# A change to a kernel

A Trainium2 kernel in Tile. Each change is traced through the code before it is run; then its result is given, and at the end why.

## The inputs

From the reference program:

~~~python
D_MODEL = 1024
BATCH = 1
SEQ = 1024
DEPTH = 1
CHUNK = 64
MLSTM_HEADS = 8
MLSTM_HEAD_DIM = D_MODEL // MLSTM_HEADS
MLSTM_WIDTH = MLSTM_HEADS * MLSTM_HEAD_DIM
MLSTM_CONV = 4
GATE_SOFT_CAP = 15.0
HGRN_HEADS = 8
HGRN_EXPAND = D_MODEL // HGRN_HEADS
HGRN_HEAD_DIM = D_MODEL // HGRN_HEADS
HGRN_KEY_WIDTH = HGRN_HEADS * HGRN_EXPAND
HGRN_WIDTH = HGRN_HEADS * HGRN_HEAD_DIM
HGRN_BLOCK = 16
D_FF = 2816
FFN_CONV = 3
RMS_EPS = 1e-6
NEG_BIG = -1e30
PROJ_COLS = (2 * MLSTM_WIDTH, MLSTM_WIDTH, MLSTM_WIDTH, MLSTM_HEADS, MLSTM_HEADS,
             HGRN_KEY_WIDTH, HGRN_KEY_WIDTH, HGRN_WIDTH, HGRN_WIDTH, D_MODEL, D_MODEL)
PROJ_WIDTH = sum(PROJ_COLS)
OFF_MLSTM_F = 4 * MLSTM_WIDTH + MLSTM_HEADS
kernel_name = 'hybrid_mlstm_hgrn2_convffn_adaln'
_first_inputs = setup_inputs
_narrow_inputs = setup_inputs
~~~

The reference program's inputs, by name, type and shape:

~~~text
x: float32 [1, 1024, 1024]
c: float32 [1, 1024]
ada_w: float32 [1, 1024, 6144]
ada_b: float32 [1, 6144]
mix_norm_w: float32 [1, 1024]
in_w: float32 [1, 1024, 10256]
in_b: float32 [1, 10256]
mlstm_conv_w: float32 [1, 4, 2048]
mlstm_conv_b: float32 [1, 2048]
mlstm_norm_w: float32 [1, 1024]
hgrn_lower_bounds: float32 [1, 1024]
hgrn_norm_w: float32 [1, 1024]
out_w: float32 [1, 1024, 1024]
ffn_norm_w: float32 [1, 1024]
ffn_up_w: float32 [1, 1024, 5632]
ffn_conv_w: float32 [1, 3, 5632]
ffn_conv_b: float32 [1, 5632]
ffn_down_w: float32 [1, 2816, 1024]
final_norm_w: float32 [1024]
~~~

## The kernel

This version passes the check below. Parts that the changes do not touch are left out, as marked.

~~~python
import heapq
from contextlib import ExitStack
import concourse.bass as bass
import concourse.tile as tile
from concourse import mybir
from concourse._compat import with_exitstack
F32 = mybir.dt.float32
F32R = mybir.dt.float32r
U8 = mybir.dt.uint8
AF = mybir.ActivationFunctionType
OP = mybir.AluOpType
P = 128
D = 1024
S = 1024
NT = S // P
KD = D // P
NH = 8
DFF = 2816
NF = DFF // P
EPS = 1e-6
CAP = 15.0
NEG = -1e30
OFF_Q, OFF_K, OFF_V, OFF_O, OFF_I = 0, 1024, 2048, 3072, 4096
OFF_HQ, OFF_HF, OFF_HV, OFF_HG, OFF_GA, OFF_GB = 4112, 5136, 6160, 7184, 8208, 9232
PW = 10256
RING = 4
RAW = 4
NJ = NF // 2
WIDE = 1056
MPACE = 3
APACE = 12
FPACE = 5
HPACE = 4
HLEAD = 6
FR0 = 1
AT1 = 5
AT = 6
LO = 4
DN0 = 150
DNPACE = 90
FR = 14
DEFER = 6
H2 = (1, 4, 5, 3)
PAIRS = (0, 4, 1, 2, 5, 3, 6, 7)
KSCALE = float(P) ** -0.5
def bcast_row(ap, off, n):
    return bass.AP(tensor=ap.tensor, offset=ap.offset + off, ap=[[0, P], [1, n]])
def rows_of(ap, off, n):
    return bass.AP(tensor=ap.tensor, offset=ap.offset + off, ap=[[P, n], [1, P]])
@with_exitstack
def trunk(ctx, tc, x, c, ada_w, ada_b, mix_norm_w, in_w, in_b, mlstm_conv_w, mlstm_conv_b,
# ... lines 52 to 54 left out
    PE, ACT, DVE, POOL, SP = nc.tensor, nc.scalar, nc.vector, nc.gpsimd, nc.sync
    PSUM = bass.MemoryType.PSUM
    ctx.enter_context(tc.manual_schedule())
    consts = ctx.enter_context(tc.tile_pool(name="consts", bufs=1))
    hpool = ctx.enter_context(tc.tile_pool(name="hpool", bufs=1))
    wpool = ctx.enter_context(tc.tile_pool(name="wpool", bufs=RING))
    small = ctx.enter_context(tc.tile_pool(name="small", bufs=2))
    vso = ctx.enter_context(tc.tile_pool(name="vso", bufs=1))
    vv = ctx.enter_context(tc.tile_pool(name="vv", bufs=1))
    mm = ctx.enter_context(tc.tile_pool(name="mm", bufs=4, space=PSUM))
    sd = ctx.enter_context(tc.tile_pool(name="sd", bufs=4, space=PSUM))
    mix = ExitStack()
    gt = mix.enter_context(tc.tile_pool(name="gt", bufs=1, side="right"))
    ev = mix.enter_context(tc.tile_pool(name="ev", bufs=2, side="right"))
    pw = mix.enter_context(tc.tile_pool(name="pw", bufs=1, side="right"))
# ... lines 70 to 77 left out
    def mm_bank():
        return mm.tile([P, 512], F32, name="mmb")
    def sd_bank():
        return sd.tile([P, 512], F32, name="sdb")
    clock = {"slot": 0, "seq": 0}
    tasks = []
    def spawn(gen, delay=0):
        clock["seq"] += 1
        heapq.heappush(tasks, (clock["slot"] + delay, clock["seq"], gen))
    def step():
        due, _, gen = heapq.heappop(tasks)
        clock["slot"] = max(clock["slot"], due)
        w = next(gen, None)
        if w is not None:
            spawn(gen, w)
    def tick():
        clock["slot"] += 1
        while tasks and tasks[0][0] <= clock["slot"]:
            step()
    def force(cond):
        while not cond():
            step()
    def later(delay, fn, *a):
        def g():
            fn(*a)
            return
            yield
        spawn(g(), delay)
    def run(gen):
        for _ in gen:
            tick()
    ident = consts.tile([P, P], F32, name="ident")
    ones = consts.tile([P, P], F32, name="ones")
    nhalf = consts.tile([P, 32], F32, name="nhalf")
    negm = gt.tile([P, P], F32, name="negm")
    lmask = gt.tile([P, 64 + 3 * 192], U8, name="lmask")
    POOL.memset(ident, 0.0)
    POOL.affine_select(out=ident, in_=ident, compare_op=OP.not_equal, fill=1.0, base=0,
                       pattern=[[-1, P]], channel_multiplier=1)
    POOL.memset(ones, 1.0)
    POOL.memset(nhalf, -0.5)
    def load_rows(q, r, parts):
        o = 0
        for ap, off, k in parts:
            q.dma_start(out=r[o:o + k, :], in_=rows_of(ap, off, k))
            o += k
        return o
    def rows_to_cols(dst, r, n):
        ps = sd_bank()
        PE.transpose(ps[:, :n], r[:n, :], ident[:n, :n])
        DVE.tensor_copy(dst, ps[:, :n])
    def rstd_into(dst, ms, scale):
        n = dst.shape[-1]
        DVE.tensor_scalar(dst, ms, scale, EPS, op0=OP.mult, op1=OP.add)
        POOL.tensor_tensor(out=dst, in0=dst, in1=nhalf[:, :n], op=OP.pow)
    hi_T = hpool.tile([P, KD, S], F32R, name="hiT")
    lo_T = hpool.tile([P, KD, S], F32R, name="loT")
    class Stream:
        def __init__(self):
            self.items, self.raw, self.parts = [], {}, {}
            self.nload = self.nsplit = 0
            self.wpos = []
        def add(self, srcs, k, n, ready=None):
            self.items.append((srcs, k, n, ready))
            self.wpos.append(len(self.items) - 1)
            return len(self.wpos) - 1
        def load(self):
            i = self.nload
            self.nload += 1
            srcs, k, n, ready = self.items[i]
            if ready is not None:
                force(ready)
            t = wpool.tile([P, WIDE], F32, name="wraw", bufs=RAW)
            v = t[:, :k * n].rearrange("p (k n) -> p k n", k=k)
            for lo, ln, src in srcs:
                SP.dma_start(out=v[:, :, lo:lo + ln], in_=src)
            self.raw[i] = t
        def split(self):
            self.split_hi()()
        def split_hi(self):
# ... lines 158 to 163 left out
            hi = wpool.tile([P, WIDE], F32R, name="whi")
            lo = wpool.tile([P, WIDE], F32R, name="wlo")
# ... lines 166 to 168 left out
            def split_lo(eng=DVE):
                eng.tensor_tensor(out=lo[:, :k * n], in0=t, in1=hi[:, :k * n].bitcast(F32),
                                  op=OP.subtract)
            return split_lo
        def ahead(self, w):
            w = min(w + RING, len(self.wpos) - 1)
            last = self.wpos[w]
            while self.nsplit <= last:
                self.split()
            while self.nload < min(last + 1 + RAW, len(self.items)):
                self.load()
        def after(self, w, delay):
            n = min(w + RING, len(self.wpos) - 1)
            if delay and self.items[self.wpos[n]][1] == KD:
                later(delay, self.ahead, w)
            else:
                self.ahead(w)
        def get(self, w):
            if self.wpos[w] not in self.parts:
                self.ahead(w - RING)
            return self.parts[self.wpos[w]]
    st = Stream()
    def col_src(wm, col, n):
        return wm.rearrange("(k p) n -> p k n", p=P)[:, :, col:col + n]
    def tok_items(wm, col, extra=None):
        r = []
        for j in range(4):
            srcs = [(0, 512, col_src(wm, col, 512)[:, 2 * j:2 * j + 2, :])]
            n = 512
            if extra is not None:
                srcs.append((512, 16, col_src(wm, extra, 16)[:, 2 * j:2 * j + 2, :]))
                n = 528
            r.append(st.add(srcs, 2, n))
        return r
    def feat_item(wm, col):
        return st.add([(0, P, col_src(wm, col, P))], KD, P)
# ... lines 205 to 227 left out
    def feat_half(item, half):
        whi, wlo = st.get(item)
        ps = mm_bank()
        hs = slice(half * 512, half * 512 + 512)
        for k in range(KD):
            for w, a in ((whi, hi_T), (whi, lo_T), (wlo, hi_T)):
                PE.matmul(ps, lhsT=w[:, k, :], rhs=a[:, k, hs],
                          start=(k == 0 and w is whi and a is hi_T),
                          stop=(k == KD - 1 and w is wlo))
            if k < KD - 1:
                yield
        return ps
    def feat_block(item, evac):
        for half in range(2):
            ps = yield from feat_half(item, half)
            if half == 1:
                st.ahead(item)
            evac(half, ps)
            yield
    plan = {}
    modc = consts.tile([P, 16], F32, name="modc")
    cs = consts.tile([P, KD], F32, name="csil")
    def ada_rest():
        def load(i):
            blk, q = divmod(i, 4)
            t = ev.tile([P, 2, 256], F32, name="araw")
            SP.dma_start(out=t, in_=col_src(adaw, 2 * D + blk * 256, 256)[:, 2 * q:2 * q + 2, :])
            return t
        nxt = load(0)
        for blk in range(16):
            a = ev.tile([P, 256], F32, name="adaacc", bufs=1)
# ... lines 259 to 284 left out
    def dn_combine():
        for j in range(NJ):
            r = pw.tile([P, 2, D], F32, name="dnr")
# ... lines 288 to 300 left out
    def combine(eng, o, x, y, op=OP.subtract):
        eng.tensor_tensor(out=o, in0=x, in1=y, op=op)
    def plan_heads(kind, hs):
        for h in hs:
            a, b = (OFF_Q, OFF_K) if kind == "A" else (OFF_HQ, OFF_HF)
            plan[kind, h, 0] = feat_item(inw, a + h * P)
            plan[kind, h, 1] = feat_item(inw, b + h * P)
# ... lines 308 to 320 left out
    bcols = consts.tile([P, 120], F32, name="bcols")
    fcols = consts.tile([P, 176], F32, name="fcols")
    fnc = consts.tile([P, 24], F32, name="fnc")
    cb3 = consts.tile([P, 16], F32, name="cb3")
    lb = consts.tile([P, KD], F32, name="lb")
    olb = consts.tile([P, KD], F32, name="olb")
    nolb = consts.tile([P, KD], F32, name="nolb")
    gmix = consts.tile([P, KD], F32, name="gmix")
    smix = consts.tile([P, 16], F32, name="smix")
    gff = consts.tile([P, KD], F32, name="gff")
    sff = consts.tile([P, KD], F32, name="sff")
    def transposed(src, hf):
        ps = sd_bank()
        for j in range(4):
            PE.transpose(ps[:, j * P:(j + 1) * P], src[:, (hf * 4 + j) * P:(hf * 4 + j + 1) * P], ident)
        return ps.rearrange("p (j t) -> p j t", j=4)
# ... lines 337 to 349 left out
    def modulate_lo(t, d, hfs=(0, 1)):
        ts = slice(t * P, (t + 1) * P)
        for hf in hfs:
            ks = slice(hf * 4, hf * 4 + 4)
            DVE.tensor_tensor(out=lo_T[:, ks, ts], in0=d[:, ks, :], in1=hi_T[:, ks, ts].bitcast(F32),
                              op=OP.subtract)
    def bias_tile(off, extra=None):
        b = ev.tile([P, 528], F32, name="bias")
        ACT.dma_start(out=b[:, :512], in_=bcast_row(in_b, off, 512))
        if extra is not None:
            ACT.dma_start(out=b[:, 512:528], in_=bcast_row(in_b, extra, 16))
        return b
    gpre = gt.tile([P, NT, 16], F32, name="gpre")
    li = gt.tile([P, NT, 8], F32, name="li")
    as_ = gt.tile([P, NT, 8], F32, name="as")
    gs = gt.tile([P, NT, 8], F32, name="gs")
    ebl = gt.tile([P, NT, 8], F32, name="ebl")
    def v_evac(v, bias, first):
        def f(t, ps):
            b3 = bias[:, :512].rearrange("p (h d) -> p h d", h=4)
            if not first:
                DVE.tensor_add(v[:, t, :, 0:P], ps[0].rearrange("p (h d) -> p h d", h=4), b3)
                return
            DVE.tensor_add(v[:, t, 0:2, 0:P], ps[0][:, :256].rearrange("p (h d) -> p h d", h=2),
                           b3[:, 0:2])
            DVE.tensor_add(v[:, t, 2, 0:8], ps[0][:, 256:264], bias[:, 256:264])
            DVE.tensor_add(v[:, t, 2, 8:P], ps[1][:, 0:120], bias[:, 264:384])
            DVE.tensor_add(v[:, t, 3, 0:P], ps[1][:, 120:248], bias[:, 384:512])
            DVE.tensor_add(gpre[:, t, :], ps[1][:, 248:264], bias[:, 512:528])
        return f
    def small_columns():
        r = ev.tile([P, 512], F32, name="ev", bufs=3)
# ... lines 382 to 393 left out
        le = small.tile([P, 32], F32, name="lbt")
# ... lines 395 to 403 left out
        POOL.affine_select(out=negm, in_=negm, compare_op=OP.is_ge, fill=NEG, base=0,
                           pattern=[[1, P]], channel_multiplier=-1)
        yield 4
        def between(v, src, step, dims, lo, width):
            POOL.affine_select(out=v, in_=src, compare_op=OP.is_ge, fill=0.0, base=-lo,
                               pattern=[[-step, dims[0]]] + dims[1], channel_multiplier=1)
            POOL.affine_select(out=v, in_=v, compare_op=OP.is_ge, fill=0.0, base=lo + width - 1,
                               pattern=[[step, dims[0]]] + [[-a, n] for a, n in dims[1]],
                               channel_multiplier=-1)
        mf = ev.tile([P, 512], F32, name="ev", bufs=3)
# ... lines 414 to 416 left out
        for i, m in enumerate((2, 8, 32)):
            yield 2
            nb = P // (4 * m)
            mf = ev.tile([P, 512], F32, name="ev", bufs=3)
# ... lines 421 to 433 left out
        POOL.affine_select(out=triu, in_=ones, compare_op=OP.is_ge, fill=0.0, base=0,
                           pattern=[[1, P]], channel_multiplier=-1)
# ... lines 436 to 438 left out
        DVE.tensor_scalar(u, e, 1.0, None, op0=OP.add)
        ACT.activation(lf, u, AF.Ln)
        DVE.scalar_tensor_tensor(w, u, 1.0, e, op0=OP.subtract, op1=OP.subtract)
# ... lines 442 to 464 left out
    def xload(sp, t, q):
        xt = sp.tile([P, D], F32, name="xt0", bufs=4)
        q.dma_start(out=xt, in_=x2d[t * P:(t + 1) * P, :])
        return xt
    def xsquare(xt, junk):
        s = small.tile([P, 2], F32, name="xss", bufs=4)
        ACT.activation(junk, xt, AF.Square, accum_out=s[:, 0:1])
        return s
    def xT_tile(sp):
        return sp.tile([P, KD, P], F32, name="xT", bufs=3)
    def xscale(xt, s):
        rstd_into(s[:, 1:2], s[:, 0:1], 1.0 / D)
        DVE.tensor_scalar(xt, xt, s[:, 1:2], None, op0=OP.mult)
    with tc.tile_pool(name="start", bufs=1) as sp:
        r0 = sp.tile([P, P], F32, name="r0")
        r1 = sp.tile([P, P], F32, name="r1")
        p1 = sp.tile([P, 32], F32, name="p1")
# ... lines 482 to 484 left out
        big = [vp.tile([P, 2, 2048], F32, name=n) for vp, n in ((vso, "so"), (vv, "v"))]
        slot = lambda k: big[k // 2 % 2][:, k % 2, :]
        acc = sp.tile([P, 2048], F32, name="ada0")
        def ada_load(k):
            SP.dma_start(out=slot(k), in_=adaw[k * P:(k + 1) * P, 0:2048])
# ... lines 490 to 493 left out
        csg = sp.tile([P, KD], F32, name="csg")
# ... lines 495 to 497 left out
        def x_front(t):
            d = xT_tile(sp)
            xscale(xts[t], xsquare(xts[t], d.rearrange("p k t -> p (k t)")))
            dts.append(d)
            pvs.append([transposed(xts[t], hf) for hf in range(2)])
        def ada_cols(q):
            for f in range(4 * q, 4 * q + 4):
                PE.matmul(pms[q % 2][:, f:f + 1], lhsT=acc[:, f * P:(f + 1) * P], rhs=ones[:, 0:1],
                          start=True, stop=True)
# ... lines 507 to 528 left out
        def mix_cols(i):
            ks, fs = slice(i * 4, i * 4 + 4), slice(8 + i * 4, 12 + i * 4)
            DVE.tensor_add(smix[:, ks], pms[i][:, ks], p1[:, 8 + i * 4:12 + i * 4])
            DVE.tensor_add(smix[:, fs], pms[i][:, fs], p1[:, 16 + i * 4:20 + i * 4])
            DVE.scalar_tensor_tensor(gmix[:, ks], smix[:, fs], 1.0, p1[:, ks], op0=OP.add, op1=OP.mult)
        mod0 = lambda i: modulate(0, dts[0], gmix, smix, pvs[0], (DVE, ACT), (i,))
        mix_cols(0)
        mod0(0)
# ... lines 537 to 546 left out
        def late_x(t):
            front = max(FR0, 8 * t - FR)
            at = max(AT1, 8 * t - AT)
            pre = 0 if t < 5 else 8 * t - 34
            yield pre
            xt = xts[t] if t < 4 else xload(sp, t, ACT)
            yield front - pre
            if t > 1:
                xscale(xt, xsquare(xt, acc[:, t % 2 * D:t % 2 * D + D]))
# ... lines 556 to 563 left out
        v_first = vv.tile([P, NT, 4, 129], F32, name="v")
# ... lines 565 to 570 left out
        run(tok_block(plan["A", "v", 0], v_evac(v_first, b1, True), 528,
                      before=lambda t: force(lambda: t in done_x)))
    hds = ExitStack()
    hd = hds.enter_context(tc.tile_pool(name="hd", bufs=1))
    def hdt(shape, tag, dt=F32):
        return hd.tile(shape, dt, name=tag, bufs=2 if tag in ("q", "k") else 1)
    bq = lambda j: bcols[:, j:j + 1]
    convw = lambda tap, j: bcols[:, 48 + tap * 16 + j:49 + tap * 16 + j]
    def conv_head(j, scale, dst):
        pre = hdt([P, 1028], "pre")
        POOL.memset(pre[:, 0:3], 0.0)
        acc = hdt([P, 1028], "acc")
        def work(half):
            hs = slice(half * 512, half * 512 + 512)
            o = half * 512
            for tap in range(3):
                DVE.scalar_tensor_tensor(acc[:, hs], pre[:, o + tap:o + tap + 512], convw(tap, j),
                                         acc[:, hs], op0=OP.mult, op1=OP.add)
                if tap < 2:
                    yield 1
            ACT.activation(dst[:, hs], acc[:, hs], AF.Sigmoid)
            yield 2
            DVE.scalar_tensor_tensor(dst[:, hs], acc[:, hs], scale, dst[:, hs], op0=OP.mult, op1=OP.mult)
        def f(half, ps):
            o = half * 512
            ACT.activation(pre[:, 3 + o:515 + o], ps, AF.Identity, bias=bq(j))
            ACT.activation(acc[:, o:o + 512], ps, AF.Identity, bias=cb3[:, j:j + 1], scale=convw(3, j))
            spawn(work(half), 1)
        return f
    CG = ((0, 1, 2), (3, 4, 5), (6, 7))
    side_done = set()
    def out_mult(so, inited, hl, c0, n, src):
        i = 0
# ... lines 604 to 615 left out
    def mlstm_side(key, prev, hl, h, qx, k, R, prev_fin, inited, ss, den, a):
        while (prev is not None and prev not in side_done) or not (prev_fin is None or prev_fin):
            yield 1
        row = hdt([P, NT, P], "row")
# ... lines 620 to 625 left out
        POOL.tensor_tensor(out=row, in0=row, in1=negm.unsqueeze(1).to_broadcast([P, NT, P]), op=OP.add)
        yield 4
        POOL.tensor_tensor(out=qt, in0=qt, in1=q, op=OP.mult)
# ... lines 629 to 649 left out
        C = k[:, 0:7 * 129].rearrange("p (t d) -> p t d", t=7)
# ... lines 651 to 663 left out
        for cg in CG:
# ... lines 665 to 670 left out
            n = len(cg)
            pv = ps[:, :n * 129].rearrange("p (t d) -> p t d", t=n)
            for i, cc in enumerate(cg):
                ACT.activation(kt[:, cc, :], pv[:, i, 0:P], AF.Square, accum_out=ss[:, hl, cc:cc + 1])
            DVE.tensor_copy(den[:, hl, cg[0]:cg[0] + n], pv[:, :, P])
            out_mult(so, inited, hl, cg[0], n, pv[:, :, 0:P])
            yield MPACE
        head_scale(a[:, hl, :], ss[:, hl, :], den[:, hl, :])
        side_done.add(key)
    def hq_evac(h, qx):
        def f(half, ps):
            d = qx.rearrange("p (t x) -> p t x", t=NT)[:, half * 4:half * 4 + 4, 0:P]
            pv = ps.rearrange("p (t x) -> p t x", t=4)
            ACT.activation(d, pv, AF.Sigmoid, bias=bq(16 + h))
            DVE.scalar_tensor_tensor(d, pv, bq(16 + h), d, op0=OP.add, op1=OP.mult)
        return f
    def hf_evac(h, dst):
        def f(half, ps):
            o = slice(half * 512, half * 512 + 512)
            ACT.activation(dst[:, o], ps, AF.Sigmoid, bias=bq(24 + h))
        return f
    def hgrn_side(key, prev, hl, h, qx, f, R, prev_fin, inited, ss, a):
        yield 1
        while (prev is not None and prev not in side_done) or not (prev_fin is None or prev_fin):
            yield 1
        X = qx.rearrange("p (t x) -> p t x", t=NT)
        Y, Q = X[:, :, 0:P], X[:, :, P:2 * P]
        K = hdt([P, S], "pre")
        f3 = f.rearrange("p (t x) -> p t x", t=NT)
        odd = lambda z: z.rearrange("p t (b two) -> p t b two", two=2)[:, :, :, 1]
        for hf in range(2):
            r = slice(hf * 512, hf * 512 + 512)
# ... lines 703 to 707 left out
        T = hdt([P, S], "row")
# ... lines 709 to 718 left out
        def scores(hf, cols):
            for b in range(2 * hf, 2 * hf + 2):
                ps = sd_bank()
                for i in range(2):
                    cc = 2 * b + i
                    PE.matmul(ps[:, i * 192:i * 192 + 192], lhsT=K[:, cc * P:(cc + 1) * P],
                              rhs=cols(cc), start=True, stop=True)
                yield sc[:, 2 * b:2 * b + 2, :], ps[:, :384].rearrange("p (t x) -> p t x", t=2)
        def select(o, mk, d):
            while len(mk.shape) < len(d.shape):
                mk = mk.unsqueeze(1)
            DVE.copy_predicated(o, mk.to_broadcast(list(d.shape)), d)
        def mul(o, x, y, e=DVE):
            e.tensor_tensor(out=o, in0=x, in1=y, op=OP.mult)
        halves = (slice(0, NT // 2), slice(NT // 2, NT))
        pair = lambda z: z.rearrange("p (t b two) -> p t b two", t=NT, two=2)
        f4, K2 = pair(f), pair(K)
        Y2, Q2 = (z.rearrange("p t (b two) -> p t b two", two=2) for z in (Y, Q))
        t2 = tot[1].rearrange("p (t b) -> p t b", t=NT)
        lanes = []
        for m, lv in ((2, 1), (8, 3), (32, 5)):
            nb = P // (4 * m)
            blocks = lambda z: z.rearrange("p t (b q j) -> p t b q j", q=4, j=m)
            lanes.append((m, nb, tot[lv].rearrange("p (t b q) -> p t b q", t=NT, q=4),
                          tot[lv + 1].rearrange("p (t b q) -> p t b q", t=NT, q=2), blocks(Q), blocks(Y),
                          K.rearrange("p (t b q j) -> p t b q j", t=NT, q=4, j=m),
                          X.rearrange("p t (y b x) -> p t y b x", y=2, x=4 * m)[:, :, :, :, m:]))
        def widen(gi, h):
            m, nb, Tm, T2, Q4, Y4, K4, cols = lanes[gi]
            bc = lambda z: z.unsqueeze(3).to_broadcast([P, NT // 2, nb, m])
            mul(Y4[:, h, :, 1], Q4[:, h, :, 3], bc(Tm[:, h, :, 2]))
            mul(Y4[:, h, :, 2], Q4[:, h, :, 2], bc(Tm[:, h, :, 1]))
            mul(Y4[:, h, :, 3], Y4[:, h, :, 1], bc(Tm[:, h, :, 1]))
        for hf, h in enumerate(halves):
            for o, d in scores(hf, lambda cc: X[:, cc, 0:192]):
                DVE.tensor_mul(o, d[:, :, 0:P], ident.unsqueeze(1).to_broadcast([P, 2, P]))
                select(odd(o), lmask[:, 0:64], d[:, :, P:192])
# ... lines 756 to 760 left out
        for gi, (m, nb, Tm, T2, Q4, Y4, K4, cols) in enumerate(lanes):
            bc = lambda z: z.unsqueeze(3).to_broadcast([P, NT // 2, nb, m])
            mo = 64 + gi * 192
            mk = lmask[:, mo:mo + 96].rearrange("p (b x) -> p b x", b=nb)
# ... lines 765 to 768 left out
            for hf, h in enumerate(halves):
                for o, d in scores(hf, lambda cc: cols[:, cc]):
                    ov = o.rearrange("p t (b x) -> p t b x", b=nb)
                    dy = d[:, :, 0:96].rearrange("p t (b x) -> p t b x", b=nb)
# ... lines 773 to 796 left out
        C = f[:, 0:7 * P].rearrange("p (t d) -> p t d", t=7)
# ... lines 798 to 813 left out
        for b in range(2):
            ps = sd_bank()
            for i in range(4):
# ... lines 817 to 819 left out
                if cc:
                    PE.matmul(o, lhsT=Q[:, cc, :], rhs=C[:, cc - 1, :], start=False, stop=True)
            pv = ps.rearrange("p (t d) -> p t d", t=4)
            for i in range(4):
                cc = 4 * b + i
                ACT.activation(kt[:, cc, :], pv[:, i, :], AF.Square, accum_out=ss[:, hl, cc:cc + 1])
            out_mult(so, inited, hl, 4 * b, 4, pv)
            yield 3
        head_scale(a[:, hl, :], ss[:, hl, :], None)
        side_done.add(key)
    def gate_evac(so, inited, bias, silu):
        def f(t, ps):
            e = ev.tile([P, 512], F32, name="ev", bufs=3)
            DVE.tensor_add(e, ps[0], bias[:, :512])
            g = e
            if silu:
                g = ev.tile([P, 512], F32, name="ev", bufs=3)
# ... lines 837 to 854 left out
    def head_scale(a, ss, den):
        if den is None:
            rstd_into(a, ss, 1.0 / P)
            return
        r = small.tile([P, NT], F32, name="hs_r")
        DVE.tensor_scalar(r, den, -1.0, None, op0=OP.mult)
        DVE.scalar_tensor_tensor(den, den, 1.0, r, op0=OP.max, op1=OP.max)
        DVE.reciprocal(r, den)
        DVE.tensor_mul(ss, ss, r)
        DVE.tensor_mul(ss, ss, r)
        rstd_into(a, ss, 1.0 / P)
        DVE.tensor_mul(a, a, r)
    def split_cols(ps, hf, t):
        ts = slice(t * P, (t + 1) * P)
        pv = ps.rearrange("p (j t) -> p j t", j=4)
        hv = hi_T[:, hf * 4:hf * 4 + 4, ts]
        ACT.activation(hv, pv, AF.Copy)
        DVE.tensor_tensor(out=lo_T[:, hf * 4:hf * 4 + 4, ts], in0=pv, in1=hv.bitcast(F32),
                          op=OP.subtract)
    yt_done = set()
    def gate_row(i, vec, gv, gb):
        SP.dma_start(out=gv, in_=bass.AP(tensor=gate_dram.tensor, offset=gate_dram.offset + i * D,
                                         ap=[[0, P], [1, D]]))
        SP.dma_start(out=gb, in_=bcast_row(ada_b, vec * D, D))
        POOL.tensor_tensor(out=gv, in0=gv, in1=gb, op=OP.add)
        return gv
    def mix_round(g, kind, v, prev_fin):
        A = kind == "A"
        first = A and g == 0
        last = not A and g == 1
        R = {"v": v, "so": None}
        ss = small.tile([P, 4, NT], F32, name="hss")
        den = small.tile([P, 4, NT], F32, name="hden") if A else None
        a = small.tile([P, 4, NT], F32, name="ha")
        inited = set()
        keys = []
        def head(hl):
# ... lines 892 to 894 left out
            if hl >= 2:
                force(lambda: keys[hl - 2] in side_done)
            prev = keys[hl - 1] if hl else None
            qx = hdt([P, 2 * S], "q")
# ... lines 899 to 908 left out
        if not first:
            head(0)
            v = vv.tile([P, NT, 4, 129], F32, name="v")
# ... lines 912 to 914 left out
            run(tok_block(plan[kind, "v", g], v_evac(v, b1, False)))
            force(lambda: prev_fin is None or bool(prev_fin))
            R["v"] = v
        b2 = bias_tile((OFF_O if A else OFF_HG) + g * 512)
        b3 = bias_tile((OFF_GA if A else OFF_GB) + g * 512)
        so = R["so"] = vso.tile([P, NT, 512], F32, name="so")
# ... lines 921 to 926 left out
        nrm = ev.tile([P, 528], F32, name="bias")[:, :512]
        ACT.dma_start(out=nrm, in_=bcast_row(mlstm_norm_w if A else hgrn_norm_w, g * 512, 512))
        head(3)
        gdone = set()
        ybuf, yh = {}, {}
        def fin_load(t):
            rows = slice(t * P, (t + 1) * P)
            if last:
                yb = hdt([P, 2 * S], "q")[:, 0:S] if t % 3 == 2 else hdt([P, S], ("kt", "row")[t % 3])
                SP.dma_start(out=yb[:, :512], in_=y_dram[2][rows, :])
                ybuf[t], yh[t] = yb, yb[:, 512:1024]
            else:
                if t % 2 == 0:
                    ybuf[t // 2] = hdt([P, S], ("kt", "row")[t // 2 % 2])
                yh[t] = ybuf[t // 2][:, t % 2 * 512:t % 2 * 512 + 512]
            SP.dma_start(out=yh[t], in_=y_dram[g][rows, :])
        def fin_scale(t):
            rows = slice(t * P, (t + 1) * P)
            y = ev.tile([P, 512], F32, name="ev", bufs=3) if A else yh[t]
# ... lines 946 to 958 left out
        def fin_split(t):
            for hf in range(2):
                ps = sd_bank()
                for j in range(4):
                    o = hf * 512 + j * P
                    PE.transpose(ps[:, j * P:(j + 1) * P], ybuf[t][:, o:o + P], ident)
                split_cols(ps, hf, t)
            yt_done.add(t)
        def finisher():
            while keys[3] not in side_done:
                yield 1
            if not A:
                fin_load(0)
                fin_load(1)
            yield 2
            for t in range(NT):
                while t not in gdone:
                    yield 1
                fin_scale(t)
                if last and t >= 1:
                    yield 2
                    fin_split(t - 1)
                if not A and t + 2 < NT:
                    fin_load(t + 2)
                yield FPACE - 2 if last else FPACE
            if last:
                yield 4
                fin_split(NT - 1)
            fin_done.append(1)
        fin_done = []
        spawn(finisher(), 1)
        def gate_m():
            while keys[2] not in side_done or not ada_done:
                yield 1
            yield 12
            gates["m"] = gate_row(0, 2, hdt([P, S], "k"), hdt([P, 2 * S], "q")[:, 0:S])
        if last:
            spawn(gate_m(), 1)
        ge = gate_evac(so, inited, b3, False)
        def g_evac(t, ps):
            ge(t, ps)
            if not A:
                POOL.tensor_tensor(out=so[:, t, :], in0=so[:, t, :], in1=nrm, op=OP.mult)
            gdone.add(t)
        run(tok_block(plan[kind, "g", g], g_evac))
        force(lambda: keys[3] in side_done)
        return fin_done
    fd = mix_round(0, "A", v_first, None)
    fd = mix_round(0, "B", None, fd)
    fd = mix_round(1, "A", None, fd)
    fin_done = mix_round(1, "B", None, fd)
    DVE.tensor_add(sff, modc[:, 0:8], fnc[:, 8:16])
    DVE.tensor_add(gff, modc[:, 8:16], fnc[:, 16:24])
    DVE.scalar_tensor_tensor(gff, gff, 1.0, fnc[:, 0:8], op0=OP.add, op1=OP.mult)
    ss1 = consts.tile([P, 2, NT], F32, name="ss1")
    rs1 = consts.tile([P, NT], F32, name="rs1")
    def square(n, t, src, junk):
        ACT.activation(junk, src, AF.Square, accum_out=ss1[:, n, t:t + 1])
    def o_evac(n, seq):
        xts, at = {}, {t: i for i, t in enumerate(seq)}
        def xload(t):
            xt = hdt([P, 1028], "pre" if at[t] % 2 else "acc")
            SP.dma_start(out=xt[:, :512], in_=x2d[t * P:(t + 1) * P, n * 512:n * 512 + 512])
            xn = None
            if n == 1:
                xn = hdt([P, S], "row" if at[t] % 2 else "kt")
                SP.dma_start(out=xn[:, :512], in_=x1_dram[t][:, :512])
            xts[t] = xt, xn
        def f(t, ps):
            if at[t] == 0:
                xload(t)
            if at[t] + 1 < NT:
                xload(seq[at[t] + 1])
            xt, xn = xts[t]
            xv = xt[:, 512:1024]
            DVE.tensor_mul(xv, ps[0], gates["m"][:, n * 512:n * 512 + 512])
            POOL.tensor_tensor(out=xv, in0=xv, in1=xt[:, :512], op=OP.add)
            def rest():
                square(n, t, xv, xt[:, :512])
                SP.dma_start(out=x1_dram[t][:, n * 512:n * 512 + 512], in_=xv)
            if n == 0:
                later(3, rest)
            else:
                spawn(h2_tail(t, xv, xn, rest), 3)
        return f
    h2_done = set()
    run(tok_block(plan["out", 0], o_evac(0, range(NT)), before=lambda t: force(lambda: t in yt_done)))
    force(lambda: bool(fin_done))
    mix.close()
    fzs = ExitStack()
    fz = fzs.enter_context(tc.tile_pool(name="fz", bufs=1, side="right", reuse_waits="tile"))
    sq2 = vso.tile([P, 2, 4, 512], F32R, name="so")
    sq3 = vv.tile([P, 2, 4, 512], F32R, name="v")
    sq4 = fz.tile([P, 2, 4, 512], F32R, name="s4")
    quarter = {
        "a11": (hi_T[:, 0:4, 0:512], lo_T[:, 0:4, 0:512]),
        "a12": (hi_T[:, 4:8, 0:512], lo_T[:, 4:8, 0:512]),
        "a22": (hi_T[:, 4:8, 512:1024], lo_T[:, 4:8, 512:1024]),
        "s1": (hi_T[:, 0:4, 512:1024], lo_T[:, 0:4, 512:1024]),
        "s2": (sq2[:, 0], sq2[:, 1]),
        "s3": (sq3[:, 0], sq3[:, 1]),
        "s4": (sq4[:, 0], sq4[:, 1]),
    }
    stmp = hdt([P, 2, 4, P], "k")
    dts = {}
    def put(name, t, src):
        ts = slice(t % 4 * P, t % 4 * P + P)
        h, l = (q[:, :, ts] for q in quarter[name])
        ACT.activation(h, src, AF.Copy)
        DVE.tensor_tensor(out=l, in0=src, in1=h.bitcast(F32), op=OP.subtract)
    def h2_tail(t, xv, xn, rest):
        rest()
        yield H2[0]
        DVE.tensor_add(rs1[:, t:t + 1], ss1[:, 0, t:t + 1], ss1[:, 1, t:t + 1])
        rstd_into(rs1[:, t:t + 1], rs1[:, t:t + 1], 1.0 / D)
        yield H2[1]
        if t < 4:
            dts[t] = hdt([P, 2, KD, P], "q")
        d = dts[t % 4][:, t // 4]
        for n, s in ((0, xn[:, :512]), (1, xv)):
            DVE.tensor_scalar(xn[:, n * 512:n * 512 + 512], s, rs1[:, t:t + 1], None, op0=OP.mult)
        yield H2[2]
        pvs = [transposed(xn, hf) for hf in range(2)]
        for k in range(KD):
            pv = pvs[k // 4][:, k % 4, :]
            if k < 4:
                ACT.activation(d[:, k, :], pv, AF.Identity, bias=sff[:, k:k + 1], scale=gff[:, k:k + 1])
            else:
                DVE.tensor_scalar(d[:, k, :], pv, gff[:, k:k + 1], sff[:, k:k + 1],
                                  op0=OP.mult, op1=OP.add)
        yield H2[3]
        if t < 4:
            put("a11", t, d[:, 0:4])
            put("a12", t, d[:, 4:8])
        else:
            eng = DVE if t == NT - 1 else POOL
            d0 = dts[t - 4][:, 0]
            s1, s2 = stmp[:, 0], stmp[:, 1]
            combine(eng, s1, d[:, 0:4], d[:, 4:8], OP.add)
            combine(eng, s2, s1, d0[:, 0:4])
            put("a22", t, d[:, 4:8])
            combine(POOL, d[:, 0:4], d0[:, 0:4], d[:, 0:4])
            combine(eng, d0[:, 4:8], d0[:, 4:8], s2)
            yield 1
            put("s2", t, s2)
            put("s3", t, d[:, 0:4])
            put("s1", t, s1)
            yield 1
            put("s4", t, d0[:, 4:8])
        h2_done.add(t)
    uraw, tmps, parts = {}, {}, {}
    def up_load(f):
        r = []
        for j in (f, NF + f):
            w = wpool.tile([P, WIDE], F32, name="wraw", bufs=RAW)[:, :KD * P]
            w = w.rearrange("p (k n) -> p k n", k=KD)
            SP.dma_start(out=w, in_=col_src(upw, j * P, P))
            r.append(w)
        uraw[f] = r
    def up_combine(f):
        ug, uv = uraw[f]
        tt = fz.tile([P, 8, P], F32, name="tt")
        t4 = fz.tile([P, 4, P], F32, name="t4")
        combine(POOL, tt[:, 0:4], uv[:, 0:4], ug[:, 0:4])
        combine(POOL, tt[:, 4:8], uv[:, 4:8], tt[:, 0:4])
        combine(POOL, uv[:, 0:4], uv[:, 4:8], uv[:, 0:4])
        combine(POOL, t4, ug[:, 4:8], tt[:, 4:8])
        tmps[f] = tt, t4
    def two(h, l, src):
        ACT.activation(h, src, AF.Copy)
        DVE.tensor_tensor(out=l, in0=src, in1=h.bitcast(F32), op=OP.subtract)
        return h, l
    def ring(name):
        return wpool.tile([P, WIDE], F32R, name=name)[:, :KD * P].rearrange("p (k n) -> p k n", k=KD)
    def up_split(f, what):
        if what == "d":
            parts[f, what] = two(fz.tile([P, 4, P], F32R, name="whd", bufs=2),
                                 fz.tile([P, 4, P], F32R, name="wld", bufs=2), tmps[f][1])
        else:
            src = tmps[f][0] if what == "b" else uraw[f]["ac".index(what)]
            parts[f, what] = two(ring("whi"), ring("wlo"), src)
    def early(kp):
        (lambda: up_split(0, "a"), lambda: up_split(1, "a"), lambda: None, lambda: None)[kp]()
    up_load(0)
    up_load(1)
    up_combine(0)
    run(tok_block(plan["out", 1], o_evac(1, PAIRS), seq=PAIRS, after=early))
    fw = lambda tap, j: fcols[:, tap * 44 + j:tap * 44 + j + 1]
    fb = lambda j: fcols[:, 132 + j:133 + j]
    banks = {}
    def up_mm(f, bank, what, half, a, first=False, last=False):
        wh, wl = (w[:, half * 4:half * 4 + 4, :] for w in parts[f, what])
        ah, al = quarter[a]
        for k in range(4):
            for i, (w, x) in enumerate(((wh, ah), (wh, al), (wl, ah))):
                PE.matmul(bank, lhsT=w[:, k, :], rhs=x[:, k, :], start=first and k == 0 and i == 0,
                          stop=last and k == 3 and i == 2, skip_group_check=True)
            yield
    def up_head(f):
        nb = mm_bank if f % 2 == 0 else sd_bank
        banks[f] = x, y, w = nb(), nb(), nb()
        yield from up_mm(f, x, "a", 0, "a11", first=True)
        yield from up_mm(f, y, "a", 1, "a12", first=True, last=True)
    zt, z_done = {}, set()
    def up_rest(f):
        x, y, w = banks[f]
        pg = up.tile([P, 1028], F32, name="pg")
        pv = up.tile([P, 1028], F32, name="pv")
        cg = up.tile([P, S], F32, name="cg", bufs=2)
        cv = up.tile([P, S], F32, name="cv", bufs=3)
        for pre in (pg, pv):
            POOL.memset(pre[:, 0:2], 0.0)
        snap = lambda: up.tile([P, 512], F32, name="sn", bufs=3)
        half = lambda h: slice(h * 512, h * 512 + 512)
        body = lambda pre, h: pre[:, 2 + h * 512:514 + h * 512]
        def taps(pre, cnv, j, h):
            for tap in range(2):
                o = h * 512 + tap
                DVE.scalar_tensor_tensor(cnv[:, half(h)], pre[:, o:o + 512], fw(tap, j), cnv[:, half(h)],
                                         op0=OP.mult, op1=OP.add)
        def gate(h):
            ACT.activation(cg[:, half(h)], body(pg, h), AF.Identity, bias=fb(f), scale=fw(2, f))
            yield 1
            taps(pg, cg, f, h)
            ACT.activation(pg[:, half(h)], cg[:, half(h)], AF.Sigmoid)
            yield 2
            DVE.tensor_mul(cg[:, half(h)], cg[:, half(h)], pg[:, half(h)])
        def value(h):
            taps(pv, cv, NF + f, h)
            POOL.tensor_tensor(out=cv[:, half(h)], in0=cv[:, half(h)], in1=cg[:, half(h)], op=OP.mult)
        def store():
            j = f // 2
            yield 1
            if f % 2 == 0:
                zt[j] = cv
                return
            z0, z1 = zt[j], cv
            s12 = up.tile([P, 2, 512], F32, name="s12")
            s4 = up.tile([P, 512], F32, name="s4z")
            combine(POOL, s12[:, 0], z0[:, half(1)], z1[:, half(1)], OP.add)
            combine(POOL, z0[:, half(1)], z0[:, half(0)], z0[:, half(1)])
            combine(POOL, s12[:, 1], s12[:, 0], z0[:, half(0)])
            combine(POOL, s4, z1[:, half(0)], s12[:, 1])
            yield 10
            SP.dma_start(out=zd[j][0], in_=z0)
            SP.dma_start(out=zd[j][1], in_=z1)
            SP.dma_start(out=zd[j][2], in_=s12.rearrange("p a n -> p (a n)"))
            SP.dma_start(out=zd[j][3][:, :512], in_=s4)
            z_done.add(j)
        def finish():
            yield 1
            value(0)
            yield 1
            value(1)
            spawn(store(), 1)
        s1 = snap()
        ACT.activation(s1, x, AF.Copy)
        DVE.tensor_add(body(pg, 0), s1, y)
        spawn(gate(0), 1)
        yield from up_mm(f, x, "b", 1, "s2")
        s2 = snap()
        ACT.activation(s2, x, AF.Copy)
        yield from up_mm(f, w, "c", 0, "s3", first=True)
        s7 = snap()
        ACT.activation(s7, w, AF.Copy)
        yield from up_mm(f, x, "b", 0, "s1")
        s4 = snap()
        ACT.activation(s4, x, AF.Copy)
        POOL.tensor_tensor(out=body(pv, 1), in0=s4, in1=s7, op=OP.add)
        yield from up_mm(f, w, "d", 0, "a22", last=True)
        DVE.tensor_add(body(pg, 1), s2, w)
        spawn(gate(1), 1)
        ACT.activation(cv[:, half(1)], body(pv, 1), AF.Identity, bias=fb(NF + f), scale=fw(2, NF + f))
        yield from up_mm(f, x, "c", 1, "s4", last=True)
        ACT.activation(body(pv, 0), x, AF.Copy)
        ACT.activation(cv[:, half(0)], x, AF.Identity, bias=fb(NF + f), scale=fw(2, NF + f))
        spawn(finish(), 1)
    def prep(f):
        def g():
            if f + 1 < NF:
                up_load(f + 1)
            if f > 1:
                up_combine(f)
                yield 5
                up_split(f, "a")
                yield 5
                up_split(f, "b")
                yield 6
                up_split(f, "d")
                yield 4
                up_split(f, "c")
        spawn(g(), 1)
    def first_prep():
        yield 2
        up_split(0, "b")
        up_split(0, "d")
        up_combine(1)
        yield 4
        up_split(0, "c")
    def second_prep():
        up_load(2)
        yield 6
        up_split(1, "b")
        up_split(1, "d")
        yield 8
        up_split(1, "c")
    spawn(first_prep())
    force(lambda: all(t in h2_done for t in range(4)))
    run(up_head(0))
    run(up_head(1))
    force(lambda: len(h2_done) == NT)
    hds.close()
    up = hds.enter_context(tc.tile_pool(name="up", bufs=1, reuse_waits="tile"))
    spawn(second_prep())
    run(up_rest(0))
    prep(2)
    run(up_rest(1))
    def z_item(j, i, n):
        return zd[j][i][:, n * 512:n * 512 + 512].unsqueeze(1)
    def t_item(j, i, n):
        return td[j][:, i, n * 512:n * 512 + 512].unsqueeze(1)
    def d_item(j, i, n):
        f = 2 * j + i
        return downw[f * P:(f + 1) * P, n * 512:n * 512 + 512].unsqueeze(1)
    phases = ((0, 0, d_item, 0, 0), (1, 0, d_item, 1, 0), (2, 1, t_item, 1, 1), (0, 1, t_item, 0, 1),
              (2, 0, t_item, 0, 0), (1, 1, t_item, 1, 0), (3, 0, d_item, 1, 1))
    st = Stream()
    steps = [[st.add([(0, 512, z_item(j, zi, zn)), (512, 512, src(j, i, n))], 1, D,
                     ready=lambda j=j: j in z_done) for j in range(NJ)] for zi, zn, src, i, n in phases]
    for f in range(2, NF):
        if f + 1 < NF:
            prep(f + 1)
        else:
            for i, d in enumerate((1, 2, 3, 4)):
                later(d, st.load)
            for d in (10, 16, 24):
                later(d, st.split)
        run(up_head(f))
        run(up_rest(f))
    xb = [mm_bank() for _ in range(4)]
    def down_mm(w, bank, t, first=False, last=False):
        h, l = st.get(w)
        ts = slice(t * P, t * P + P)
        for i, (a, b) in enumerate(((h, h), (h, l), (l, h))):
            PE.matmul(bank, lhsT=a[:, 0, ts], rhs=b[:, 0, 512:1024], start=first and i == 0,
                      stop=last and i == 2, skip_group_check=True)
    def down_phase(ws, bk, first, last, hold=0):
        n = NJ - hold
        for j in range(n):
            for t in range(4):
                down_mm(ws[j], bk[t], t, first and j == 0, last and j == NJ - 1)
                if t < 3:
                    yield
            st.ahead(ws[j])
            yield
        for t in range(4) if hold else ():
            for j in range(n, NJ):
                down_mm(ws[j], bk[t], t, False, last and j == NJ - 1)
                if j < NJ - 1:
                    yield
            finish_last(t)
            yield
    run(down_phase(steps[0], xb, True, False))
    force(lambda: len(z_done) == NJ)
    hds.close()
    fzs.close()
    dz = ctx.enter_context(tc.tile_pool(name="dz", bufs=1, reuse_waits="tile"))
    dy = ctx.enter_context(tc.tile_pool(name="dy", bufs=1, side="right", reuse_waits="tile"))
    xo = dz.tile([P, NT, D], F32, name="xo")
    fnw = dz.tile([P, D], F32, name="fnw")
    gb = dz.tile([P, D], F32, name="gb")
    def rows():
        ACT.dma_start(out=fnw, in_=bcast_row(final_norm_w, 0, D))
        gates["f"] = gate_row(1, 5, dy.tile([P, D], F32, name="gf"), gb)
        yield 4
        for t in range(NT):
            SP.dma_start(out=xo[:, t, :], in_=x1_dram[t])
            yield 4
    def snapshot(name, bk):
        s = dy.tile([P, 4, 512], F32, name=name)
        for t in range(4):
            ACT.activation(s[:, t, :], bk[t], AF.Copy)
        return s
    def add_out(t, n, c):
        r = slice(n * 512, n * 512 + 512)
        POOL.tensor_tensor(out=c, in0=c, in1=gates["f"][:, r], op=OP.mult)
        POOL.tensor_tensor(out=xo[:, t, r], in0=xo[:, t, r], in1=c, op=OP.add)
        yield 4
        square(n, t, xo[:, t, r], c)
    def final(t, end=False):
        DVE.tensor_add(rs1[:, t:t + 1], ss1[:, 0, t:t + 1], ss1[:, 1, t:t + 1])
        rstd_into(rs1[:, t:t + 1], rs1[:, t:t + 1], 1.0 / D)
        yield 1 if end else 4
        for n in range(2):
            r = slice(n * 512, n * 512 + 512)
            DVE.scalar_tensor_tensor(xo[:, t, r], xo[:, t, r], rs1[:, t:t + 1], fnw[:, r],
                                     op0=OP.mult, op1=OP.mult)
            if end:
                (SP, ACT)[n].dma_start(out=out2d[t * P:(t + 1) * P, r], in_=xo[:, t, r])
        if not end:
            SP.dma_start(out=out2d[t * P:(t + 1) * P, :], in_=xo[:, t, :])
    def finish_last(t):
        r = slice(512, 1024)
        DVE.tensor_mul(tail[:, t % 2, :], xb[t], gates["f"][:, r])
        DVE.tensor_add(xo[:, t, r], xo[:, t, r], tail[:, t % 2, :])
        square(1, t, xo[:, t, r], tail[:, t % 2, :])
        spawn(final(t, t == 3), 1)
    def g_c11():
        for t in range(4):
            DVE.tensor_add(s1[:, t, :], s1[:, t, :], yb[t])
        for t in range(4):
            yield from add_out(t, 0, s1[:, t, :])
    def g_c22():
        for t in range(4):
            POOL.tensor_tensor(out=s4[:, t, :], in0=s4[:, t, :], in1=s7[:, t, :], op=OP.add)
            yield from add_out(t + 4, 1, s4[:, t, :])
            yield 2
    def g_c21():
        for t in range(4):
            DVE.tensor_add(s2[:, t, :], s2[:, t, :], wb[t])
        for t in range(4):
            yield from add_out(t + 4, 0, s2[:, t, :])
            yield 3
            yield from final(t + 4)
    spawn(rows(), 1)
    s1 = snapshot("sa", xb)
    yb = [sd_bank() for _ in range(4)]
    run(down_phase(steps[1], yb, True, True))
    spawn(g_c11(), 1)
    run(down_phase(steps[2], xb, False, False))
    s2 = snapshot("sb", xb)
    wb = [sd_bank() for _ in range(4)]
    run(down_phase(steps[3], wb, True, False))
    s7 = snapshot("sc", wb)
    run(down_phase(steps[4], xb, False, False))
    s4 = snapshot("sa", xb)
    spawn(g_c22(), 1)
    run(down_phase(steps[5], wb, False, True))
    spawn(g_c21(), 1)
    tail = dz.tile([P, 2, 512], F32, name="gb")
    run(down_phase(steps[6], xb, False, True, 4))
    force(lambda: not tasks)
_INS = ['x', 'c', 'ada_w', 'ada_b', 'mix_norm_w', 'in_w', 'in_b', 'mlstm_conv_w', 'mlstm_conv_b',
        'mlstm_norm_w', 'hgrn_lower_bounds', 'hgrn_norm_w', 'out_w', 'ffn_norm_w', 'ffn_up_w',
        'ffn_conv_w', 'ffn_conv_b', 'ffn_down_w', 'final_norm_w']
def kernel(**inputs):
    import numpy as _np
    import concourse.bacc as _bacc
    import concourse.tile as _tile
    from concourse import mybir as _mybir
    from concourse.bass_utils import run_bass_kernel_spmd as _run
    nc = _bacc.Bacc("TRN2", target_bir_lowering=False, num_devices=1,
                    dynamic_dma_scratch_size=1024)
    arrays, args = {}, []
    for name in _INS:
        a = _np.ascontiguousarray(inputs[name])
        arrays[f"in_{name}_dram"] = a
        args.append(nc.dram_tensor(f"in_{name}_dram", a.shape, _mybir.dt.from_np(a.dtype),
                                   kind="ExternalInput").ap())
    args.append(nc.dram_tensor("out_0_dram", (1, S, D), _mybir.dt.float32, kind="ExternalOutput").ap())
    with _tile.TileContext(nc) as tc:
        trunk(tc, *args)
    r = _run(nc, [arrays], core_ids=[0])
    return r.results[0]["out_0_dram"]
~~~

## The check

Each version is built for the chip and then run in the instruction-level simulator with its race detector on. The run must end, and the outputs must be finite and agree with the reference within bounds. A version can fail by a data race, a semaphore race, a deadlock, NaN or inf, wrong values, a read of memory that it has not written, or a refusal by the build. The simulator fills memory that was never written with NaN and refuses most reads of bytes that still belong to an earlier tile. Tile gives a tile its slot at its first write; tiles of one tag take their slots in the order in which the code first writes them, while other ready work may be reordered; a deadlock over slots is found when the kernel is built.

## Change 1, to the kernel above

~~~diff
--- before.py
+++ after.py
@@ -1163,11 +1163,10 @@
     def up_rest(f):
         x, y, w = banks[f]
         pg = up.tile([P, 1028], F32, name="pg")
-        pv = up.tile([P, 1028], F32, name="pv")
+        pv = vpre[0]
         cg = up.tile([P, S], F32, name="cg", bufs=2)
         cv = up.tile([P, S], F32, name="cv", bufs=3)
-        for pre in (pg, pv):
-            POOL.memset(pre[:, 0:2], 0.0)
+        DVE.memset(pg[:, 0:2], 0.0)
         snap = lambda: up.tile([P, 512], F32, name="sn", bufs=3)
         half = lambda h: slice(h * 512, h * 512 + 512)
         body = lambda pre, h: pre[:, 2 + h * 512:514 + h * 512]
@@ -1180,8 +1179,9 @@
             ACT.activation(cg[:, half(h)], body(pg, h), AF.Identity, bias=fb(f), scale=fw(2, f))
             yield 1
             taps(pg, cg, f, h)
+            yield 2
             ACT.activation(pg[:, half(h)], cg[:, half(h)], AF.Sigmoid)
-            yield 2
+            yield 1
             DVE.tensor_mul(cg[:, half(h)], cg[:, half(h)], pg[:, half(h)])
         def value(h):
             taps(pv, cv, NF + f, h)
@@ -1269,6 +1269,8 @@
     force(lambda: len(h2_done) == NT)
     hds.close()
     up = hds.enter_context(tc.tile_pool(name="up", bufs=1, reuse_waits="tile"))
+    vpre = [up.tile([P, 1028], F32, name="pv")]
+    DVE.memset(vpre[0][:, 0:2], 0.0)
     spawn(second_prep())
     run(up_rest(0))
     prep(2)
~~~

### Trace

1. The hunks in order.
 - Hunk 1: `pv` stops being a per-call tile of tag "pv" and becomes `vpre[0]`. The POOL memsets of columns 0:2 of `pg` and `pv` become `DVE.memset(pg[:, 0:2], 0.0)` alone.
 - Hunk 2: in `gate(h)`, a `yield 2` goes between `taps` and the Sigmoid, and the `yield 2` before `DVE.tensor_mul(cg, cg, pg)` becomes `yield 1`.
 - Hunk 3: after the "up" pool opens, one [P, 1028] F32 tile of tag "pv" is made and its columns 0:2 are zeroed by DVE.

2. Does the zero pad of the persistent `pv` survive all 22 trips? Writes to `pv` are `body(pv, 1)`, columns 514:1026, and `body(pv, 0)`, columns 2:514. `taps` reads from `o = h*512+tap`, so columns 0:512, 1:513, 512:1024 and 513:1025. Nothing after the memset writes columns 0:2, and every other column read has been written by the same f. The pad holds.

3. `pg` is different, because the Sigmoid writes `pg[:, half(0)]`, columns 0:512, pad included. It keeps a fresh tile and a memset for each f, so the values are right. DVE may write fp32 SBUF, so the operand is legal.

4. Can f+1 overwrite `pv` before f's `value` reads it? `finish` is spawned with delay 1 at the end of `up_rest(f)`, and `value(0)` and `value(1)` are emitted at 2 and 3 ticks. The next write, `body(pv, 1)` on POOL, comes after three `up_mm` calls, 12 ticks into `up_rest(f+1)`. The reads precede the write in the code, and both name one tile, so Tile's access history gives the WAR wait. Closed.

5. Space: the tag "pv" held one slot of the same size before, so the pool's total does not grow.

6. Now the new delays, counted by the clock. Let S be the slot when `spawn(gate(1), 1)` runs in `up_rest(0)`. After it come only the four yields of `up_mm(f, x, "c", 1, "s4", last=True)`, which are ticks S+1 to S+4.
 - Before: Identity at S+1, taps and Sigmoid at S+2, `yield 2`, multiplication at S+4. The last reader of `pg` was emitted on the last tick of the call.
 - After: Identity at S+1, taps at S+2, Sigmoid at S+4, `yield 1`, multiplication due at S+5.

7. What is emitted between S+4 and S+5? `up_rest(0)` resumes, emits its two last ACT instructions, spawns `finish` and ends. `run` does not tick on the end of a generator. `prep(2)` only spawns. Then `run(up_rest(1))` enters the body with no tick and no `up_head` in front, since `run(up_head(1))` stood earlier. It makes a new `pg`, emits `DVE.memset(pg[:, 0:2], 0.0)`, then `s1` and `DVE.tensor_add(body(pg, 0), s1, y)`. Its first yield is in `up_mm(f, x, "b", 1, "s2")`, and only that tick, S+5, emits f=0's `DVE.tensor_mul(cg[:, half(1)], ..., pg[:, half(1)])`.

8. The tag "pg" has `bufs=1`. The new `pg` gets its slot at its first write, the DVE memset, and needs the old `pg` released, which depends on all the old tile's accessors, the late multiplication among them. That multiplication is also on DVE and comes later in the code. The kernel runs under `tc.manual_schedule()`, and the Trainium skill's PSUM page states that the VectorE queue is strict FIFO. The memset waits for a multiplication that stands behind it in its own queue.

9. Could the same shape have been harmless before? The old `pv` memset for f=1 also preceded f=0's `value` reads, but it stood on POOL while the readers were on DVE, so no single queue held both ends, and no instruction ahead of those readers on DVE had to wait for that memset. Here both ends share DVE.

10. Middle and last trips: for f from 2 to 21, `run(up_head(f))` gives 8 ticks before `up_rest(f)`, so the multiplication at S+5 comes first. Within one f, `gate(0)` ends at five ticks from its spawn, long before `gate(1)`. Only the step from f=0 to f=1 closes the cycle, and it is met on every run.

11. Weighing: the pad, the WAR on `pv`, space and legality all close. The slot wait on `pg` between f=0 and f=1 does not, and a cycle over slots is found at the build. One reservation remains: if the builder moved the ready multiplication ahead of the blocked memset, the cycle would vanish; manual scheduling speaks against that. The forecast is a deadlock.

Verdict before the run: it deadlocks (chance of passing: 9 in 100).

### Result

The version deadlocked.

~~~text
DeadlockException: Deadlock detected!
Tile wraw_10592 (needed by I-10593, InstDMACopy from kernel.py::1115) is waiting for a slot of tag 'wraw' (without tag= or offset=, a tile's tag is its name) of pool 'wpool' (bufs=4); all of that tag's slots are held by wraw_10372, wraw_10374, wraw_10476, wraw_10478.
Tile pg_10465 (needed by I-10468, InstMemset from kernel.py::1169) is waiting for a slot of tag 'pg' (without tag= or offset=, a tile's tag is its name) of pool 'up' (bufs=1); all of that tag's slots are held by pg_10362.
If the tiles on a line above must be live at the same time, raise bufs= for their tag or give some of them another tag.
  line 1421, in kernel: with _tile.TileContext(nc) as tc:
~~~

## Trying a fix

Steps 6 to 8 found it: I-10468 is the `pg` memset for f=1, and pg_10465 waits on pg_10362, f=0's tile. The wraw_10592 line follows from the stalled DVE queue. `gate(1)` must emit its multiplication by S+4, as before the added `yield 2`.

~~~diff
--- before.py
+++ after.py
@@ -1180,5 +1180,5 @@
             yield 1
             taps(pg, cg, f, h)
-            yield 2
+            yield 1
             ACT.activation(pg[:, half(h)], cg[:, half(h)], AF.Sigmoid)
             yield 1
~~~

Identity comes at S+1, taps at S+2, Sigmoid at S+3 and the multiplication at S+4, before `up_rest(0)` resumes and the next `pg` is written. The Sigmoid still stands apart from the taps, and the persistent `pv` with its single memset stays. No tile or byte is added. The remaining risk is a second fault around `pv`, now the first tile of the pool "up"; its last reads precede the next writes by many ticks, so it weighs little. Chance of passing: 92 in 100.

The patched version passed the check.

The run confirms that the split stays buildable with one tick between `taps` and the Sigmoid; it was not run on a chip. The patch cures the fault for the check and gives up one of the two added ticks. "must emit its multiplication by S+4" is too strong: a tick between `run(up_rest(0))` and `run(up_rest(1))` would also put the product ahead of the new `pg` memset.

## Why change 1 failed

The rule comes from the code and the message: where a tag has one slot, a new tile's first write must not precede, in one engine's order, the old tile's last reader. Before the change the product of `gate(1)` was emitted at S+4, on the last tick of `up_rest(0)`, ahead of the next `pg`. That margin was zero ticks, and the patch restores it.

On a chip. The build stops while the instructions are being ordered, so no program exists and nothing reaches a chip.

The trace in hindsight. The forecast was right. Steps 6 to 8 decided it, and recounted, the four ticks of the last `up_mm`, the 12 ticks of step 4 and the 8 of step 10 agree with the code.

Step 11 left open whether the builder would move the ready product ahead of the blocked memset; what `manual_schedule` does is not printed, so that rested on a guess. The result settles that it did not. The `wraw` line was not forecast. No second fault was named, and the patched version showed none in the check.

To carry over. When a change delays the last reader of a single-slot tile inside a spawned generator, count ticks to where the next tile of that tag is first written, especially where two calls run back to back. Where the engine keeps the order of the code, as in this build, the slot is never freed if that write comes earlier on the reader's own engine, or if an instruction ahead of the reader on that engine has to wait for that write.
